# A change to a kernel

A Trainium2 kernel in raw Bass. Each change is traced through the code before it is run; then its result is given, and at the end why.

## The inputs

From the reference program:

~~~python
D_MODEL = 1024
BATCH = 1
SEQ = 1024
DEPTH = 1
DEC_BATCH = 8
DEC_SEQ = 8
PAST_LEN = 1024
PAGE_SIZE = 128
HEAD_DIM = 64
MIX_WIDTH = D_MODEL
N_HEADS = MIX_WIDTH // HEAD_DIM
H_A = N_HEADS // 2
R_A = 4
G_A = H_A // R_A
H_B = N_HEADS - H_A
ROT_DIM = HEAD_DIM // 4
ROPE_THETA = 500000.0
CMP_STRIDE = 16
CMP_LEN = 2 * CMP_STRIDE
CMP_HID = 2 * HEAD_DIM
SLC_BLK = 64
SLC_TOP = 16
N_LOCAL = 2
FORCE_BONUS = 1.0e4
WIN_A = 512
DIL_PAIRS = ((128, 1), (512, 4), (2048, 16))
DIL_MAX = 2048
Q_BLK = 128
WIN_PAD = -(-WIN_A // Q_BLK) * Q_BLK
CONV_W = 3
D_FF = ((8 * D_MODEL // 3 + 255) // 256) * 256
EPS = 1e-6
TINY = 1e-30
SCALE = HEAD_DIM ** -0.5
SPLITS = (H_A * HEAD_DIM, 2 * G_A * HEAD_DIM, 2 * G_A * HEAD_DIM, 2 * G_A * HEAD_DIM, 3 * H_A, H_B * HEAD_DIM, 2 * H_B * HEAD_DIM)
IN_DIM = sum(SPLITS)
kernel_name = 'hybrid_nsa_dilated_convglu_step'
~~~

The reference program's inputs, by name, type and shape:

~~~text
x_prompt: float32 [1, 1024, 1024]
x_sample: float32 [8, 8, 1024]
cache_cmp: float32 [80, 128, 2, 2, 64]
cache_slc: float32 [80, 128, 2, 2, 64]
state_win: float32 [8, 512, 2, 2, 64]
state_dil: float32 [8, 1024, 2, 8, 64]
state_conv: float32 [8, 2, 2816]
page_table: int32 [8, 8]
g_attn: float32 [1024]
w_in: float32 [1024, 2840]
gq_a: float32 [64]
gk_cmp: float32 [64]
gk_slc: float32 [64]
gk_win: float32 [64]
gq_b: float32 [64]
gk_b: float32 [64]
pe_cmp_k: float32 [32, 64]
w1_cmp_k: float32 [2048, 128]
w2_cmp_k: float32 [128, 64]
pe_cmp_v: float32 [32, 64]
w1_cmp_v: float32 [2048, 128]
w2_cmp_v: float32 [128, 64]
w_o: float32 [1024, 1024]
g_ffn: float32 [1024]
w_gate: float32 [1024, 2816]
w_up: float32 [1024, 2816]
conv_w: float32 [3, 2816]
conv_b: float32 [2816]
w_down: float32 [2816, 1024]
~~~

## The kernel

This version passes the check below. Parts that the changes do not touch are left out, as marked.

~~~python
from contextlib import ExitStack
import numpy as np
import concourse.bass as bass
from concourse import mybir
F32 = mybir.dt.float32
F32R = mybir.dt.float32r
I32 = mybir.dt.int32
ALU = mybir.AluOpType
ACT = mybir.ActivationFunctionType
AX = mybir.AxisListType.X
P = 128
D = 1024
SEQ = 1024
DB = 8
DT = 8
PAST = 1024
NS = DB * DT
E = 64
HA = 8
HB = 8
GA = 2
RA = HA // GA
# ... lines 23 to 27 left out
PAGES = PAST // PAGE
# ... lines 29 to 32 left out
NCMP = PAST // CMP_STRIDE - 1
KC = D // P
TILES = SEQ // P
TOK = SEQ + NS
BIG = 1.0e30
CLAMP = 1.0e20
# ... lines 39 to 41 left out
        self.eng, self.sem, self.n, self.i, self.per = eng, sem, 0, None, 0
    def value(self):
        return self.n if self.i is None else self.i * self.per + self.n
    def step(self, ins):
        self.n += 1
        ins.then_inc(self.sem, 1)
        self.eng.wait_ge(self.sem, self.value())
    def enter(self, i, per, first=0):
# ... lines 50 to 74 left out
    src = t["state_win"][:, DT:WIN].rearrange("b s c g e -> b (s c g e)").rearrange("b (p n) -> b p n", p=rows // 8)
    dst = o["win_sample"][:, 0:rows].rearrange("b s c g e -> b (s c g e)").rearrange("b (p n) -> b p n", p=rows // 8)
# ... lines 77 to 83 left out
        sem = lambda name: ctx.enter_context(nc.semaphore(name))
# ... lines 85 to 138 left out
        def loop_tiles(eng, body, chain=None, per=0):
# ... lines 140 to 384 left out
    mult = sum(((delta >= 0) & (delta <= w) & (delta % d == 0)).astype(np.float64) for w, d in ((128, 1), (512, 4), (2048, 16)))
    return np.where(mult > 0, -np.log(np.maximum(mult, 1.0)), BIG).astype(np.float32)
NBLK = PAST // SLC_BLK
KD = 6
KDW = KD * P
SDW = KDW + NS
SWW = WIN + NS
# ... lines 392 to 439 left out
    sample = np.concatenate([s_dil, n_dil[:, NS - DT:], s_win, n_causal[:, NS - DT:], s_zero, blocks, overlap, same, n_dil, n_causal], 1)
# ... lines 441 to 448 left out
    k.smask = sb("k_smask", [P, S_ALL])
# ... lines 450 to 461 left out
    sem = lambda name: ctx.enter_context(nc.semaphore(name))
# ... lines 463 to 469 left out
    b.vc = sb("a_vc", [NS, DB, P])
# ... lines 471 to 473 left out
    b.vn_new = sb("a_vn_new", [NS, 2, P])
# ... lines 475 to 479 left out
    b.q_in = [sem(f"a_q_in{k}") for k in range(2)]
    b.kv_in = [sem(f"a_kv_in{k}") for k in range(2)]
    b.kdk_in, b.kdv_in = sem("a_kdk_in"), sem("a_kdv_in")
# ... lines 483 to 486 left out
        self.sp, self.t, self.b = sp, t, b
# ... lines 488 to 492 left out
        src = (self.qb if p < HB else self.qa)[:, :, p % 8 * E:(p % 8 + 1) * E]
# ... lines 494 to 503 left out
        dst, done = ((self.b.kd_k, self.b.kdk_in), (self.b.kd_v, self.b.kdv_in))[c]
# ... lines 505 to 511 left out
def prepare(nc, t, o, scratch, const, b):
# ... lines 513 to 515 left out
    with ExitStack() as ctx:
        sb = lambda name, shape, dt=F32: ctx.enter_context(nc.sbuf_tensor(name, shape, dt))
        sem = lambda name: ctx.enter_context(nc.semaphore(name))
# ... lines 519 to 527 left out
        turned = [ctx.enter_context(nc.psum_tensor(f"c_turned{k}", [P, 512], F32)) for k in range(4)]
        hidden = [ctx.enter_context(nc.psum_tensor(f"c_hidden{k}", [P, 2, 4, NS], F32)) for k in range(2)]
# ... lines 530 to 533 left out
        t_filled = sem("c_t_filled")
        t_evac = [sem(f"c_t_evac{k}") for k in range(4)]
        pe_done, pe_copied, hid_done, hid_read, tanh_in, tanh_done, gelu_done, kv_done, kv_read, kv_out, gates_up, zeroed, vchain = (
            sem("c_" + x) for x in ("pe_done", "pe_copied", "hid_done", "hid_read", "tanh_in", "tanh_done", "gelu_done", "kv_done", "kv_read",
                                    "kv_out", "gates_up", "zeroed", "vchain"))
        block = ctx.enter_context(nc.Block())
        first = 4
        chunk = lambda m, n: first + 8 * m + n
        def width(m):
            return P if m < PROMPT else NS
# ... lines 544 to 753 left out
ORDER_D = [("d", 7), ("d", 6), ("d", 1), ("d", 0), ("sd", 0), ("d", 5), ("d", 4), ("d", 3), ("d", 2)]
ORDER_N = [("l", 7), ("l", 6), ("c", 0), ("w", 7), ("w", 6), ("sc", 0), ("l", 1), ("l", 0), ("w", 1), ("w", 0), ("l", 5), ("l", 4), ("w", 5), ("w", 4),
           ("sl", 0), ("l", 3), ("l", 2), ("w", 3), ("w", 2), ("sw", 0)]
ND, NN = len(ORDER_D), len(ORDER_N)
PASSES = HB + HA
UNITS = [(k, p, j) for p in range(PASSES) for k, j in (ORDER_D if p < HB else ORDER_N)]
NU = len(UNITS)
UNIT = {u: n for n, u in enumerate(UNITS)}
LAG_T, LAG_V = 3, 4
STAGES = NU + LAG_V + 2
# ... lines 764 to 766 left out
def key_blocks(kind, j):
    return (max(0, j - WIN // P), j + 1) if kind == "w" else (0, j + 1)
# ... lines 769 to 780 left out
    turn = {s: [] for s in range(-1, STAGES)}
# ... lines 782 to 819 left out
def prompt_chunks(u):
    kind, p, j = UNITS[u]
    if kind == "c":
        return 2
    a, z = key_blocks(kind, j)
    return -(-(z - a) // 4)
def chunk_plan(turn):
    chunk, parts = {}, {}
# ... lines 828 to 835 stand in the diff
            if kind in "dlwc":
# ... lines 837 to 839 left out
            else:
                for n in range(1 if kind == "sc" else 2):
# ... lines 842 to 851 stand in the diff
        if kind in "dlw" and j % 2 == 0:
            job[kind, p, j] = len(job)
# ... lines 854 to 860 stand in the diff
PS_ALL = 7 * P + P
ROWS = {"sd": P, "sc": NS, "sl": NS, "sw": NS}
WIDTH = {"sd": SDW, "sc": NCMP, "sl": PAST + NS, "sw": SWW}
def attend(nc, t, o, scratch, const, b, past_out):
# ... lines 865 to 870 stand in the diff
        sem = lambda name: ctx.enter_context(nc.semaphore(name))
# ... lines 872 to 882 left out
        e_ring = sb("l_e", [P, E_SLOTS, E_W])
# ... lines 884 to 888 left out
        pS = sb("l_pS", [P, PS_ALL])
        so = sb("l_so", [P, P])
        nmin = sb("l_nmin", [P, E_SLOTS])
        nmin2 = sb("l_nmin2", [NS, 1])
        total = sb("l_total", [P, E_SLOTS])
        rtot = sb("l_rtot", [P, E_SLOTS])
        c_min = sb("l_c_min", [P, TILES])
        c_sum = sb("l_c_sum", [P, TILES])
        sel = sb("l_sel", [NS, 3, NBLK])
        selm = sb("l_selm", [NS, 2])
        oa_s = sb("l_oa_s", [P, RA * DT])
        oT_s = sb("l_oT_s", [P, 8, NS])
        kd_flat = b.kd_k[:].rearrange("p j n -> p (j n)")
        ks_k, ks_v = (kd_flat[:, x * SEQ:(x + 1) * SEQ].rearrange("p (a n) -> p a n", a=PAGES) for x in range(2))
# ... lines 903 to 931 stand in the diff
        def last_job(m):
            if m < HB:
                return JOB["d", m, 2]
            return JOB["l" if m % 2 == 0 else "w", HB + RA * ((m - HB) // 2) + RA - 1, 2]
        last_score = lambda m: UNIT["d", m, 2] if m < HB else UNIT["l" if m % 2 == 0 else "w", HB + RA * ((m - HB) // 2) + RA - 1, 2]
        BEFORE = {m: max([x for x in range(m) if slot_of(x) == slot_of(m)], default=None) for m in range(12)}
# ... lines 938 to 942 left out
        unit_at = lambda s, lag: s - lag if 0 <= s - lag < NU else None
        sample = lambda u: UNITS[u][0][0] == "s"
# ... lines 945 to 948 left out
        def _(sp):
# ... lines 950 to 968 left out
            for s in stages():
# ... lines 970 to 1002 left out
                if s == base(HB):
                    done(sp, masked, UNIT["d", HB - 1, 2])
                    sp.dma_start(masks[:, 0:SEQ], t["masks"][:, M_SLC:M_SLC + SEQ]).then_inc(mask_in, 16)
                if p > 0 and at == LAG_V + 1:
                    store(p - 1)
                if s < NU and p >= HB and at in (7, 17):
# ... lines 1009 to 1015 stand in the diff
            sp.wait_ge(oT_out, 16)
            sp.wait_ge(win_out, 16)
        @block.gpsimd
        def _(pool):
            ch = Chain(pool, pool_c)
            for x in (pT_hi, pT_lo):
                for k in range(2):
# ... lines 1023 to 1039 stand in the diff
                kind, p, j = UNITS[u]
                k = u % E_SLOTS
                done(pool, rt_ready, u)
                if kind == "c":
                    e = e_ring[:, k, 0:TILES * NS].rearrange("p (a n) -> p a n", n=NS)
                    nc.gpsimd.tensor_tensor(e, e, c_sum[:].unsqueeze(2).to_broadcast([P, TILES, NS]), ALU.mult).then_inc(normed, 1)
                    return
                if sample(u):
                    r, w = ROWS[kind], WIDTH[kind]
                    e, rt = e_ring[0:r, k, 0:w], rtot[0:r, k:k + 1]
                    if kind == "sd":
                        nc.gpsimd.tensor_scalar(e, e, rt, 1.0, ALU.mult, ALU.mult).then_inc(normed, 1)
                    elif kind == "sc":
                        ch.step(nc.gpsimd.tensor_scalar(e_ring[0:r, k, NS:NS + w], e, rt, b.gate_s[:, sample_of(p), 0:1], ALU.mult, ALU.mult))
                        nc.gpsimd.tensor_scalar(e, e, rt, 1.0, ALU.mult, ALU.mult).then_inc(normed, 1)
                    else:
                        g = 1 if kind == "sl" else 2
                        nc.gpsimd.tensor_scalar(e, e, rt, b.gate_s[:, sample_of(p), g:g + 1], ALU.mult, ALU.mult).then_inc(normed, 1)
# ... lines 1058 to 1061 left out
                nc.gpsimd.tensor_scalar(e, e, rtot[:, k:k + 1], g, ALU.mult, ALU.mult).then_inc(normed, 1)
            for s in stages():
                p, at = pass_at(s)
# ... lines 1065 to 1070 stand in the diff
                    done(pool, masked, UNIT["sd", p - 1, 0])
                    x = S_ND + NS - DT - p * DT
                    nc.gpsimd.tensor_copy(smask[:, KDW:SDW], smask[:, x:x + NS]).then_inc(tails, 1)
                if at == 0 and p > HB:
                    done(pool, masked, UNIT["sw", p - 1, 0])
# ... lines 1076 to 1082 stand in the diff
        def _(pe):
# ... lines 1084 to 1096 stand in the diff
                    if j == 7:
                        emptied(pe, *Q_CHUNKS(p), *K_CHUNKS(m))
                    a, z = key_blocks(kind, j)
                    lhs = qT[p % 2][:, j * P:(j + 1) * P]
                    for c in range(a * P, z * P, 512):
                        w = min(512, z * P - c)
                        dst = out[:, c - a * P:c - a * P + w]
                        nc.tensor.matmul(dst, lhs, kB[slot_of(m)][:, c:c + w], start=True, stop=False)
                        last = nc.tensor.matmul(dst, lhs, kA[slot_of(m)][:, c:c + w], start=False, stop=True)
                    last.then_inc(s_filled, 1)
                elif kind == "c":
                    g = (p - HB) // RA
                    emptied(pe, ("C", g))
                    for k in range(TILES):
                        lhs, dst = qT[p % 2][:, k * P:(k + 1) * P], out[:, k * NS:(k + 1) * NS]
                        nc.tensor.matmul(dst, lhs, kc_AB[:, g, 1, :], start=True, stop=False)
                        last = nc.tensor.matmul(dst, lhs, kc_AB[:, g, 0, :], start=False, stop=True)
                    last.then_inc(s_filled, 1)
                elif kind == "sd":
                    emptied(pe, *(("kd", p, n) for n in range(KD)))
                    for c in range(0, SDW, 512):
                        w = min(512, SDW - c)
                        for a in range(4):
                            last = nc.tensor.matmul(out[32 * a:32 * a + 32, c:c + w], b.bd_dil[:, i, a, :], b.kd_T[:, a, c:c + w], start=True, stop=True)
                    last.then_inc(s_filled, 1)
                elif kind == "sc":
                    nc.tensor.matmul(out[0:NS, 0:NCMP], b.bd_nsa[:, i, :], b.kc_T[:, i, 0:NCMP], start=True, stop=True).then_inc(s_filled, 1)
                elif kind == "sl":
                    emptied(pe, *(("ksw", p, n) for n in range(2)))
                    for c in range(0, PAST, 512):
                        last = nc.tensor.matmul(out[0:NS, c:c + 512], b.bd_nsa[:, i, :], ks_T[:, c:c + 512], start=True, stop=True)
                    last.then_inc(s_filled, 1)
                    nc.tensor.matmul(ring("new", u)[0:NS, 0:NS], b.bd_nsa[:, i, :], b.kn_T[:, 0, :], start=True, stop=True).then_inc(t_filled, 1)
                else:
                    emptied(pe, ("ksw", p, 2))
                    nc.tensor.matmul(out[0:NS, 0:WIN], b.bd_nsa[:, i, :], kw_T, start=True, stop=True)
                    nc.tensor.matmul(out[0:NS, WIN:SWW], b.bd_nsa[:, i, :], b.kn_T[:, 1, :], start=True, stop=True).then_inc(s_filled, 1)
            def tr(u):
                kind, p, j = UNITS[u]
                k = u % E_SLOTS
                done(pe, normed, u)
                if kind in "dlw":
                    a, z = key_blocks(kind, j)
                    blocks = list(range(z - 1, a - 1, -1))
                    for n in range(prompt_chunks(u)):
                        dst = ring("tr", u, n)
                        for x, blk in enumerate(blocks[4 * n:4 * n + 4]):
                            last = nc.tensor.transpose(dst[:, x * P:(x + 1) * P], e_ring[:, k, (blk - a) * P:(blk - a + 1) * P], ident[:])
                        last.then_inc(t_filled, 1)
                elif kind == "c":
                    for n in range(2):
                        dst = ring("tr", u, n)
                        for x in range(4):
                            last = nc.tensor.transpose(dst[0:NS, x * P:(x + 1) * P], e_ring[:, k, (4 * n + x) * NS:(4 * n + x + 1) * NS], ident[:])
                        last.then_inc(t_filled, 1)
                elif kind == "sc":
                    dst = ring("tr", u, 0)
                    for x in range(2):
                        last = nc.tensor.transpose(dst[0:NCMP, x * NS:(x + 1) * NS], e_ring[0:NS, k, x * NS:x * NS + NCMP], ident[0:NS, 0:NS])
                    last.then_inc(t_filled, 1)
                else:
                    r, w = ROWS[kind], WIDTH[kind]
                    per = 4 if kind == "sd" else 8 if kind == "sl" else 4
                    for n in range(2):
                        dst = ring("tr", u, n)
                        for x, c in enumerate(range(n * per * P, w if n else per * P, P)):
                            cw = min(P, w - c)
                            last = nc.tensor.transpose(dst[0:cw, x * r:(x + 1) * r], e_ring[0:r, k, c:c + cw], ident[0:r, 0:r])
                        last.then_inc(t_filled, 1)
            def pv(u):
                kind, p, j = UNITS[u]
                i = sample_of(p)
                if kind in "dlw":
                    if j % 2:
                        return
                    n, m = JOB[kind, p, j], load_of(kind, p)
# ... lines 1173 to 1185 stand in the diff
                        nc.tensor.matmul(o_ps[:, 0:2 * P], vc_split[:, (p - HB) // RA, :], pc[:, j * P:(j + 2) * P], start=False, stop=False)
                    v = v_split[slot_of(m)]
# ... lines 1188 to 1191 left out
                    last.then_inc(pv_done, 1)
                    return
                if kind == "c":
                    return
# ... lines 1196 to 1203 stand in the diff
                                lhs, rhs = pS[:, k * P + 32 * a:k * P + 32 * a + 32], b.kd_v[:, k, a * P:(a + 1) * P]
                            else:
                                lhs, rhs = pS[0:NS, k * P + 32 * a:k * P + 32 * a + 32], b.vd_new[:, a * P:(a + 1) * P]
# ... lines 1207 to 1252 stand in the diff
                elif kind == "ot":
                    emptied(pe, ("pv", UNIT["sd", p, 0]))
                    dst = ring(*e)
                    last = nc.tensor.transpose(dst[:, 0:P], so[:], ident[:])
                elif kind == "sel1":
                    emptied(pe, ("tr", UNIT["sc", p, 0], 0))
                    dst = ring(*e)
                    at = PS_AT["sc"]
                    last = nc.tensor.matmul(dst[0:NS, 0:NBLK], pS[0:NCMP, at:at + NS], smask[0:NCMP, S_OVER:S_OVER + NBLK], start=True, stop=True)
                else:
                    emptied(pe, ("sel1", p))
# ... lines 1264 to 1284 stand in the diff
            src = t_ps[c % RING]
            filled(eng, *e)
# ... lines 1287 to 1302 left out
            else:
                if p == HB:
                    done(eng, s_filled, UNIT["sd", HB - 1, 0])
# ... lines 1306 to 1312 stand in the diff
            x = 0 if j % 2 else 1
            return JOB[kind, p, j - j % 2] % 2, x + 4 * n, min(4, z - a - 4 * n), j % 2
        def sample_probs(u, n):
            kind = UNITS[u][0]
            at = PS_AT[kind]
# ... lines 1318 to 1336 left out
        @block.scalar
        def _(act):
# ... lines 1339 to 1371 stand in the diff
                if sample(u):
                    r, w = ROWS[kind], WIDTH[kind]
# ... lines 1374 to 1378 left out
            def take_high(u):
                kind, p, j = UNITS[u]
                for n in range(prompt_chunks(u)):
                    src = t_ps[CH["tr", u, n] % RING]
# ... lines 1383 to 1393 stand in the diff
            for kind, n in split_at[-1]:
                split(kind, n)
            for s in stages():
# ... lines 1397 to 1400 left out
                if u is not None:
                    if not sample(u):
                        take_high(u)
                    elif UNITS[u][0] in ("sl", "sd"):
# ... lines 1405 to 1411 stand in the diff
                u = unit_at(s, LAG_V)
                if u is not None and UNITS[u][0] == "sd":
# ... lines 1414 to 1429 stand in the diff
            ch = Chain(dve, dve_c)
            copy = lambda dst, src: nc.vector.tensor_copy(dst, src)
            def mask(dst, src, m, low):
                return nc.vector.tensor_tensor_reduce(out=dst, in0=src, in1=m, scale=1.0, scalar=CLAMP, op0=ALU.add, op1=ALU.min, accum_out=low)
            def low(u):
# ... lines 1435 to 1450 stand in the diff
                    w = TILES * NS
                    e = e_ring[:, k, 0:w]
# ... lines 1453 to 1460 stand in the diff
                         sel[:, 2, :].unsqueeze(2).to_broadcast([r, NBLK, SLC_BLK]), nmin[0:r, k:k + 1]).then_inc(s_min, 1)
# ... lines 1462 to 1478 stand in the diff
                k = u % E_SLOTS
                done(dve, exped, u)
                if kind == "c":
                    e3 = e_ring[:, k, 0:TILES * NS].rearrange("p (a n) -> p a n", n=NS)
# ... lines 1483 to 1488 left out
                    nc.vector.tensor_tensor(c_sum[:], c_sum[:], g, ALU.mult).then_inc(rt_ready, 1)
# ... lines 1490 to 1492 left out
            def take_low(u):
                kind, p, j = UNITS[u]
# ... lines 1495 to 1501 stand in the diff
                        k, x, m, half = probs_at(u, n)
# ... lines 1503 to 1509 stand in the diff
                for n in range(1 if kind == "sc" else 2):
                    if n == 0 and kind in ("sl", "sd"):
                        continue
                    c = CH["tr", u, n]
# ... lines 1514 to 1540 stand in the diff
                filled(dve, *e)
                src = t_ps[c % RING]
                if kind == "ot":
# ... lines 1544 to 1560 stand in the diff
                u = unit_at(s, 0)
# ... lines 1562 to 1580 left out
                u = unit_at(s, LAG_V + 1)
# ... lines 1582 to 1590 stand in the diff
CONV_W = 3
# ... lines 1592 to 1596 left out
def finish(nc, t, o, scratch, past_out):
    with ExitStack() as ctx:
        sem = lambda name: ctx.enter_context(nc.semaphore(name))
# ... lines 1600 to 1641 left out
        py = [ps(f"o_py{k}", [P, D]) for k in range(3)]
        bank = lambda pair, n: pair[:, n * 512:(n + 1) * 512]
# ... lines 1644 to 2014 left out
            def add(i, units):
                for d in units:
                    tile, half = DOWN[d] // 2, DOWN[d] % 2
                    r = P if tile < TILES else NS
                    xs = x[0:r, tile, half * HALF:(half + 1) * HALF]
                    dve.wait_ge(d_filled, i * UNITS_D + (d + 1))
                    nc.vector.tensor_tensor(xs, pd[d % 3][0:r, :], xs, ALU.add).then_inc(d_added, 1)
# ... lines 2022 to 2085 left out
def build(nc, t, o):
    scratch = {n: nc.dram_tensor("scratch_" + n, s, F32, kind="Internal").ap() for n, s in SCRATCH.items()}
    with ExitStack() as outer:
        past_out = outer.enter_context(nc.semaphore("past_out"))
        with ExitStack() as ctx:
            const = shared_constants(nc, t, ctx)
            with ExitStack() as early:
                kd_v = early.enter_context(nc.sbuf_tensor("a_kd_v", [P, KD, 512], F32, side="right"))
# ... lines 2094 to 2103 left out
    masks, smask = tables()
# ... lines 2105 to 2120 left out
~~~

## The check

Each version is built for the chip and then run in the instruction-level simulator with its race detector on. The run must end, and the outputs must be finite and agree with the reference within bounds. A version can fail by a data race, a semaphore race, a deadlock, NaN or inf, wrong values, a read of memory that it has not written, or a refusal by the build. The simulator fills memory that was never written with NaN and refuses most reads of bytes that still belong to an earlier tile. The race detector takes semaphore waits and drains, with what follows from them, as order. Queue order serves between TensorE's matmuls and transposes, except in the row-tile case below; on another engine it does not order a compute instruction's write after an earlier compute instruction's read, whatever the distance. It also counts as data races, when nothing orders them, two engines on one PSUM bank and 32-partition quadrant, reads included; two matmuls from different row tiles of one tiling mode into one bank and quadrant; and two Pool instructions in which different Q7 cores both read or both write the same 16 partitions, the cores being counted from each operand's start partition. A wait on an engine's compute instruction covers its earlier compute instructions. Most reads of SBUF or PSUM bytes last written under another tensor's name are refused, padding included.

## Change 1, to the kernel above

~~~diff
--- before.py
+++ after.py
@@ -828,8 +828,6 @@
     def add(*key):
         chunk[key] = len(chunk)
     for s in range(-1, STAGES):
-        if 0 <= s < NU and UNITS[s][0] == "sl":
-            add("new", s)
         u = s - LAG_T
         if 0 <= u < NU:
             kind = UNITS[u][0]
@@ -842,10 +840,50 @@
                     add("tr", u, n)
         for e in turn[s]:
             add(*e)
+        if s + 1 < NU and UNITS[s + 1][0] == "sl":
+            add("new", s + 1)
         u = s - LAG_V
         if 0 <= u < NU and UNITS[u][0] in ("sd", "sc", "sl", "sw"):
             add("pv", u)
     return chunk, parts
+def by_act(e):
+    if e[0] == "Q" and e[1] > HB:
+        return True
+    if e[0] == "ksw":
+        return e[2] < 2
+    return e[0] in ("Q", "K", "kd", "C") and e[-1] % 2 == 1
+def emptying_plan(turn):
+    taken = {"a": {}, "v": {}}
+    def add(eng, *key):
+        taken[eng][key] = len(taken[eng]) + 1
+    for s in range(-1, STAGES):
+        kind = lambda lag: UNITS[s - lag][0] if 0 <= s - lag < NU else ""
+        if kind(0) == "sl":
+            add("v", "new", s)
+        u = s - LAG_T
+        if kind(LAG_T):
+            n_all = prompt_chunks(u) if kind(LAG_T) in "dlwc" else 1 if kind(LAG_T) == "sc" else 2
+            for n in range(n_all):
+                add("a" if n == 0 and kind(LAG_T) in ("sl", "sd") else "v", "tr", u, n)
+        for e in turn[s]:
+            add("a" if by_act(e) else "v", *e)
+        if kind(LAG_V) in ("sd", "sc", "sl", "sw"):
+            add("a" if kind(LAG_V) == "sd" else "v", "pv", s - LAG_V)
+    return {key: (eng, n) for eng in "av" for key, n in taken[eng].items()}
+def score_banks():
+    def width(u):
+        kind, p, j = UNITS[u]
+        if kind in "dlw":
+            a, z = key_blocks(kind, j)
+            return (z - a) * P
+        return {"c": TILES * NS, "sd": SDW, "sc": NCMP, "sl": PAST, "sw": SWW}[kind]
+    used, at, prior = [-1, -1, -1], {}, {}
+    for u in range(NU):
+        n = -(-width(u) // 512)
+        first = min(range(3 - n + 1), key=lambda x: (max(used[x:x + n]), x))
+        at[u], prior[u] = first, max(used[first:first + n])
+        used[first:first + n] = [u] * n
+    return at, prior
 def pv_jobs():
     job, total = {}, {}
     for u, (kind, p, j) in enumerate(UNITS):
@@ -854,7 +892,7 @@
             if kind in "dw":
                 total[p, j] = len(total)
     return job, total
-RING = 3
+RING = 4
 E_SLOTS = 4
 E_W = SEQ + NS
 PS_AT = {"sd": 0, "sc": 0, "sl": P, "sw": P + 9 * NS}
@@ -865,6 +903,8 @@
     ident, masks, smask = const.ident, const.masks, const.smask
     turn_at, split_at = work_plan()
     CH, PART = chunk_plan(turn_at)
+    OUT = emptying_plan(turn_at)
+    AT = {c: key for key, c in CH.items()}
     JOB, TOTAL = pv_jobs()
     with ExitStack() as ctx:
         sb = lambda name, shape, dt=F32: ctx.enter_context(nc.sbuf_tensor(name, shape, dt))
@@ -903,29 +943,36 @@
         kw_k, kw_v = (kd_flat[:, 2 * SEQ + x * WIN:2 * SEQ + (x + 1) * WIN].rearrange("p (a n) -> p a n", a=WIN // P) for x in range(2))
         kdT_flat = b.kd_T[:].rearrange("p a n -> p (a n)")
         ks_T, kw_T = kdT_flat[:, 0:PAST], kdT_flat[:, PAST:PAST + WIN]
-        s_ps = [ctx.enter_context(nc.psum_tensor(f"l_s{k}", [P, 1024], F32)) for k in range(2)]
+        s_all = ctx.enter_context(nc.psum_tensor("l_s", [P, 3 * 512], F32))
+        S_AT, S_PRIOR = score_banks()
+        s_ps = lambda u: s_all[:, S_AT[u] * 512:min(S_AT[u] * 512 + 1024, 3 * 512)]
         t_ps = [ctx.enter_context(nc.psum_tensor(f"l_t{k}", [P, 512], F32)) for k in range(RING)]
         o_ps = ctx.enter_context(nc.psum_tensor("l_o", [P, 512], F32))
         s_filled, masked, exped, rt_ready, normed = (sem("l_" + x) for x in ("s_filled", "masked", "exped", "rt_ready", "normed"))
         t_filled, hi_done, pv_done, o_copied, o_free = (sem("l_" + x) for x in ("t_filled", "hi_done", "pv_done", "o_copied", "o_free"))
-        t_evac = [sem(f"l_t_evac{k}") for k in range(RING)]
+        taken = {"a": sem("l_taken_by_act"), "v": sem("l_taken_by_dve")}
         ident_made, zeroed, tails = sem("l_ident_made"), sem("l_zeroed"), sem("l_tails")
         q_hi, q_lo, k_hi, k_lo, v_hi, v_lo, c_hi, c_lo = (sem("l_" + x) for x in ("q_hi", "q_lo", "k_hi", "k_lo", "v_hi", "v_lo", "c_hi", "c_lo"))
         sel_ready, dve_c, pool_c = sem("l_sel_ready"), sem("l_dve_c"), sem("l_pool_c")
-        s_min, n_min = sem("l_s_min"), sem("l_n_min")
+        s_min, c_shifted = sem("l_s_min"), sem("l_c_shifted")
         kvc_in, mask_in, ksk_in, ksv_in, kwk_in, kwv_in = (sem("l_" + x) for x in ("kvc_in", "mask_in", "ksk_in", "ksv_in", "kwk_in", "kwv_in"))
         acc_out = [sem(f"l_acc_out{k}") for k in range(2)]
         win_out, oT_out = sem("l_win_out"), sem("l_oT_out")
         block = ctx.enter_context(nc.Block())
+        waited = {}
+        def need(eng, event, value):
+            if waited.get((id(eng), id(event)), 0) < value:
+                waited[id(eng), id(event)] = value
+                eng.wait_ge(event, value)
         def filled(eng, *key):
-            eng.wait_ge(t_filled, CH[key] + 1)
+            need(eng, t_filled, CH[key] + 1)
         def emptied(eng, *keys):
-            for k in range(RING):
-                mine = [CH[x] for x in keys if CH[x] % RING == k]
+            for x in "av":
+                mine = [OUT[key][1] for key in keys if OUT[key][0] == x]
                 if mine:
-                    eng.wait_ge(t_evac[k], max(mine) // RING + 1)
+                    need(eng, taken[x], max(mine))
         def done(eng, event, u):
-            eng.wait_ge(event, u + 1)
+            need(eng, event, u + 1)
         last_q = lambda p: UNIT[ORDER_D[-1][0], p, ORDER_D[-1][1]] if p < HB else UNIT["w", p, 2]
         Q_CHUNKS = lambda p: [("Q", p, n) for n in range(2)]
         K_CHUNKS = lambda m: [("K", m, n) for n in range(4)]
@@ -1009,7 +1056,7 @@
                     done(sp, masked, s)
                     copy_past(sp, t, o, 2 * (p - HB) + (at == 17), past_out)
             store(PASSES - 1)
-            sp.wait_ge(t_evac[CH["pv", UNIT["sw", PASSES - 1, 0]] % RING], CH["pv", UNIT["sw", PASSES - 1, 0]] // RING + 1)
+            emptied(sp, ("pv", UNIT["sw", PASSES - 1, 0]))
             sp.dma_start(scratch["oT"], oT_s[:]).then_inc(oT_out, 16)
             for k in range(2):
                 sp.wait_ge(acc_out[k], 16 * (PASSES // 2))
@@ -1023,17 +1070,17 @@
                     nc.gpsimd.tensor_scalar(x[:, k, 0, 0:P], ident[:], 0.0, 0.0, ALU.mult, ALU.mult).then_inc(zeroed, 1)
             def split(kind, n):
                 if kind == "Q":
-                    pool.wait_ge(q_hi, n + 1)
+                    need(pool, q_hi, n + 1)
                     nc.gpsimd.tensor_tensor(q_split[:, :, E:2 * E], b.q_nat[:, n % 2], q_split[:, :, 0:E].bitcast(F32), ALU.subtract).then_inc(q_lo, 1)
                 elif kind == "K":
-                    pool.wait_ge(k_hi, n + 1)
+                    need(pool, k_hi, n + 1)
                     nc.gpsimd.tensor_tensor(k_split[:, :, E:2 * E], b.kv_nat[:, n % 2, :, 0, :], k_split[:, :, 0:E].bitcast(F32), ALU.subtract).then_inc(k_lo, 1)
                 elif kind == "V":
                     v = v_split[slot_of(n)]
-                    pool.wait_ge(v_hi, n + 1)
+                    need(pool, v_hi, n + 1)
                     nc.gpsimd.tensor_tensor(v[:, :, E:2 * E], b.kv_nat[:, n % 2, :, 1, :], v[:, :, 0:E].bitcast(F32), ALU.subtract).then_inc(v_lo, 1)
                 else:
-                    pool.wait_ge(c_hi, n + 1)
+                    need(pool, c_hi, n + 1)
                     nc.gpsimd.tensor_tensor(c_split[:, n, E:2 * E], b.kvc_nat[0:NS, n, 0, :], c_split[:, n, 0:E].bitcast(F32), ALU.subtract)
                     nc.gpsimd.tensor_tensor(vc_split[:, n, E:2 * E], b.kvc_nat[:, n, 1, :], vc_split[:, n, 0:E].bitcast(F32), ALU.subtract).then_inc(c_lo, 1)
             def norm(u):
@@ -1065,6 +1112,11 @@
                 u = unit_at(s, 1)
                 if u is not None:
                     norm(u)
+                u = unit_at(s, 0)
+                if u is not None and UNITS[u][0] == "c":
+                    done(pool, masked, u)
+                    e = e_ring[:, u % E_SLOTS, 0:TILES * NS].rearrange("p (a n) -> p a n", n=NS)
+                    nc.gpsimd.tensor_tensor(e, e, c_min[:].unsqueeze(2).to_broadcast([P, TILES, NS]), ALU.subtract).then_inc(c_shifted, 1)
                 for kind, n in split_at[s]:
                     split(kind, n)
                 if at == 0 and 0 < p < HB:
@@ -1076,7 +1128,7 @@
                     x = S_NC + NS - DT - (p - HB) * DT
                     nc.gpsimd.tensor_copy(smask[:, S_SW + WIN:S_SW + SWW], smask[:, x:x + NS]).then_inc(tails, 1)
                 if s == base(HB) + LAG_V:
-                    pool.wait_ge(pv_done, JOB["d", HB - 1, 2] + 1)
+                    need(pool, pv_done, JOB["d", HB - 1, 2] + 1)
                     for x in (pT_hi, pT_lo):
                         nc.gpsimd.tensor_scalar(x[:, 1, 5, P:2 * P], ident[:], 0.0, 0.0, ALU.mult, ALU.mult).then_inc(zeroed, 1)
         @block.tensor
@@ -1084,13 +1136,13 @@
             def ring(*key):
                 c = CH[key]
                 if c >= RING:
-                    pe.wait_ge(t_evac[c % RING], c // RING)
+                    emptied(pe, AT[c - RING])
                 return t_ps[c % RING]
             def qk(u):
                 kind, p, j = UNITS[u]
-                out = s_ps[u % 2]
-                if u >= 2:
-                    done(pe, masked, u - 2)
+                out = s_ps(u)
+                if S_PRIOR[u] >= 0:
+                    done(pe, masked, S_PRIOR[u])
                 i = sample_of(p)
                 if kind in "dlw":
                     m = load_of(kind, p)
@@ -1173,13 +1225,13 @@
                     blocks = pair_blocks(kind, j)
                     emptied(pe, *(("tr", UNIT[kind, p, x], q) for x in (j + 1, j) for q in range(prompt_chunks(UNIT[kind, p, x]))))
                     if j == 6:
-                        pe.wait_ge(v_lo, m + 1)
-                        pe.wait_ge(zeroed, 6 if kind == "w" else 4)
+                        need(pe, v_lo, m + 1)
+                        need(pe, zeroed, 6 if kind == "w" else 4)
                     first = kind != "w"
                     if first:
                         g = TOTAL[p, j]
                         if g:
-                            pe.wait_ge(o_free, g)
+                            need(pe, o_free, g)
                     else:
                         c = UNIT["c", p, 0]
                         emptied(pe, ("tr", c, 0), ("tr", c, 1))
@@ -1196,8 +1248,13 @@
                 emptied(pe, *(("tr", u, q) for q in range(1 if kind == "sc" else 2)))
                 dst = ring("pv", u)
                 at = PS_AT[kind]
+                def groups(lhs, rhs, first, last):
+                    for g in range(GA):
+                        ins = nc.tensor.matmul(dst[g * E:(g + 1) * E, 0:RA * DT], lhs[:, g * E:(g + 1) * E], rhs[:, g * RA * DT:(g + 1) * RA * DT],
+                                               start=first, stop=last)
+                    return ins
                 if kind == "sd":
-                    pe.wait_ge(b.kdv_in, 48 * (i + 1))
+                    need(pe, b.kdv_in, 48 * (i + 1))
                     for k in range(KD + 1):
                         for a in range(4):
                             if k < KD:
@@ -1207,46 +1264,46 @@
                             last = nc.tensor.matmul(dst[32 * a:32 * a + 32, 0:P], lhs, rhs, start=(k == 0), stop=(k == KD))
                     last.then_inc(t_filled, 1)
                 elif kind == "sc":
-                    nc.tensor.matmul(dst[:, 0:NS], b.vc[0:NCMP, i, :], pS[0:NCMP, at + NS:at + 2 * NS], start=True, stop=True).then_inc(t_filled, 1)
+                    groups(b.vc[0:NCMP, i, :], pS[0:NCMP, at + NS:at + 2 * NS], True, True).then_inc(t_filled, 1)
                 else:
                     if kind == "sl":
-                        pe.wait_ge(ksv_in, 16 * PAGES * (i + 1))
+                        need(pe, ksv_in, 16 * PAGES * (i + 1))
                         v, m, x = ks_v, PAGES, 0
                     else:
-                        pe.wait_ge(kwv_in, 16 * (i + 1))
+                        need(pe, kwv_in, 16 * (i + 1))
                         v, m, x = kw_v, WIN // P, 1
                     for k in range(m):
-                        nc.tensor.matmul(dst[:, 0:NS], v[:, k, :], pS[:, at + k * NS:at + (k + 1) * NS], start=(k == 0), stop=False)
-                    nc.tensor.matmul(dst[:, 0:NS], b.vn_new[:, x, :], pS[0:NS, at + m * NS:at + (m + 1) * NS], start=False, stop=True).then_inc(t_filled, 1)
+                        groups(v[:, k, :], pS[:, at + k * NS:at + (k + 1) * NS], k == 0, False)
+                    groups(b.vn_new[:, x, :], pS[0:NS, at + m * NS:at + (m + 1) * NS], False, True).then_inc(t_filled, 1)
             def extra(e):
                 kind, p = e[0], e[1]
                 i = sample_of(p)
                 if kind == "Q":
-                    pe.wait_ge(q_lo, p + 1)
+                    need(pe, q_lo, p + 1)
                     dst = ring(*e)
                     for k in range(4):
                         last = nc.tensor.transpose(dst[:, k * P:(k + 1) * P].bitcast(F32R), q_split[:, 4 * e[2] + k, :], ident_r[:])
                 elif kind == "K":
-                    pe.wait_ge(k_lo, p + 1)
+                    need(pe, k_lo, p + 1)
                     dst = ring(*e)
                     x = e[2] // 2 * E
                     for k in range(4):
                         last = nc.tensor.transpose(dst[:, k * P:(k + 1) * P].bitcast(F32R), k_split[:, e[2] % 2 * 4 + k, x:x + 2 * E], ident_r[:])
                 elif kind == "C":
-                    pe.wait_ge(c_lo, p + 1)
+                    need(pe, c_lo, p + 1)
                     dst = ring(*e)
                     for k in range(2):
                         last = nc.tensor.transpose(dst[:, k * NS:(k + 1) * NS].bitcast(F32R), c_split[:, p, k * E:k * E + 2 * E], ident_r[0:NS, 0:NS])
                 elif kind == "kd":
-                    pe.wait_ge(b.kdk_in, 48 * (i + 1))
+                    need(pe, b.kdk_in, 48 * (i + 1))
                     dst = ring(*e)
                     for a in range(4):
                         last = nc.tensor.transpose(dst[:, a * P:(a + 1) * P], b.kd_k[:, e[2], a * P:(a + 1) * P], ident[:])
                 elif kind == "ksw":
                     if e[2] < 2:
-                        pe.wait_ge(ksk_in, 16 * PAGES * (i + 1))
+                        need(pe, ksk_in, 16 * PAGES * (i + 1))
                     else:
-                        pe.wait_ge(kwk_in, 16 * (i + 1))
+                        need(pe, kwk_in, 16 * (i + 1))
                     dst = ring(*e)
                     for k in range(4):
                         last = nc.tensor.transpose(dst[:, k * P:(k + 1) * P], ks_k[:, 4 * e[2] + k, :] if e[2] < 2 else kw_k[:, k, :], ident[:])
@@ -1264,21 +1321,19 @@
                     dst = ring(*e)
                     last = nc.tensor.matmul(dst[0:NS, 0:NBLK], smask[0:NS, S_SAME:S_SAME + NS], sel[:, 0, :], start=True, stop=True)
                 last.then_inc(t_filled, 1)
-            pe.wait_ge(ident_made, 1)
+            need(pe, ident_made, 1)
             for s in stages():
-                u = unit_at(s, 0)
-                if u is not None:
-                    qk(u)
                 u = unit_at(s, LAG_T)
                 if u is not None:
                     tr(u)
                 for e in turn_at[s]:
                     extra(e)
+                u = unit_at(s + 1, 0)
+                if u is not None:
+                    qk(u)
                 u = unit_at(s, LAG_V)
                 if u is not None:
                     pv(u)
-        def by_act(e):
-            return e[0] in ("Q", "K", "kd", "ksw", "C") and e[-1] % 2 == 1
         def copy_out(eng, copy, e):
             kind, p = e[0], e[1]
             c = CH[e]
@@ -1306,7 +1361,7 @@
                 else:
                     done(eng, s_filled, UNIT["sl" if e[2] < 2 else "sw", p - 1, 0])
                 dst, src = (ks_T[:, e[2] * 512:(e[2] + 1) * 512] if e[2] < 2 else kw_T), src[:]
-            copy(dst, src).then_inc(t_evac[c % RING], 1)
+            copy(dst, src).then_inc(taken[OUT[e][0]], 1)
         def probs_at(u, n):
             kind, p, j = UNITS[u]
             a, z = key_blocks(kind, j)
@@ -1339,33 +1394,35 @@
             copy = lambda dst, src: nc.scalar.activation(dst, src, ACT.Copy)
             def split(kind, n):
                 if kind == "Q":
-                    act.wait_ge(b.q_in[n % 2], 16 * (n // 2 + 1))
+                    need(act, b.q_in[n % 2], 16 * (n // 2 + 1))
                     if n > 0:
                         filled(act, "Q", n - 1, 1)
                     copy(q_split[:, :, 0:E], b.q_nat[:, n % 2]).then_inc(q_hi, 1)
                 elif kind == "K":
-                    act.wait_ge(b.kv_in[n % 2], 32 * (n // 2 + 1))
+                    need(act, b.kv_in[n % 2], 32 * (n // 2 + 1))
                     if n > 0:
                         filled(act, "K", n - 1, 3)
                     copy(k_split[:, :, 0:E], b.kv_nat[:, n % 2, :, 0, :])
                     copy(k_split[:, :, 2 * E:3 * E], b.kv_nat[:, n % 2, :, 0, :]).then_inc(k_hi, 1)
                 elif kind == "V":
                     if BEFORE[n] is not None:
-                        act.wait_ge(pv_done, last_job(BEFORE[n]) + 1)
+                        need(act, pv_done, last_job(BEFORE[n]) + 1)
                     if n == 11:
                         filled(act, "pv", UNIT["sd", HB - 1, 0])
-                    act.wait_ge(b.kv_in[n % 2], 32 * (n // 2 + 1))
+                    need(act, b.kv_in[n % 2], 32 * (n // 2 + 1))
                     copy(v_split[slot_of(n)][:, :, 0:E], b.kv_nat[:, n % 2, :, 1, :]).then_inc(v_hi, 1)
                 else:
-                    act.wait_ge(kvc_in, 16 * 2 * GA)
+                    need(act, kvc_in, 16 * 2 * GA)
                     copy(c_split[:, n, 0:E], b.kvc_nat[0:NS, n, 0, :])
                     copy(c_split[:, n, 2 * E:3 * E], b.kvc_nat[0:NS, n, 0, :])
                     copy(vc_split[:, n, 0:E], b.kvc_nat[:, n, 1, :]).then_inc(c_hi, 1)
             def exp(u):
                 kind, p, j = UNITS[u]
                 k = u % E_SLOTS
-                done(act, masked, u)
-                if kind == "c":
+                if kind != "c":
+                    done(act, masked, u)
+                else:
+                    need(act, c_shifted, p - HB + 1)
                     e = e_ring[:, k, 0:TILES * NS]
                     nc.scalar.activation(e, e, ACT.Exp, scale=-1.0).then_inc(exped, 1)
                     return
@@ -1383,11 +1440,9 @@
                     filled(act, "tr", u, n)
                     if kind == "c":
                         if n == 0 and p > HB:
-                            act.wait_ge(pv_done, JOB["w", p - 1, 2] + 1)
+                            need(act, pv_done, JOB["w", p - 1, 2] + 1)
                         copy(pc[0:NS, n * 512:(n + 1) * 512], src[0:NS, :]).then_inc(hi_done, 1)
                         continue
-                    if n == 0 and j % 2 and JOB[kind, p, j - 1] >= 2:
-                        act.wait_ge(pv_done, JOB[kind, p, j - 1] - 1)
                     k, x, m, half = probs_at(u, n)
                     copy(pT_hi[:, k, x:x + m, half * P:(half + 1) * P], src[:, 0:m * P].rearrange("p (a n) -> p a n", n=P)).then_inc(hi_done, 1)
             copy(ident_r[:], ident[:]).then_inc(ident_made, 1)
@@ -1405,7 +1460,7 @@
                         sample_before(act, u)
                         filled(act, "tr", u, 0)
                         dst, w, r = sample_probs(u, 0)[0]
-                        copy(dst, t_ps[CH["tr", u, 0] % RING][0:r, 0:w]).then_inc(t_evac[CH["tr", u, 0] % RING], 1)
+                        copy(dst, t_ps[CH["tr", u, 0] % RING][0:r, 0:w]).then_inc(taken["a"], 1)
                 for e in turn_at[s]:
                     if by_act(e):
                         copy_out(act, copy, e)
@@ -1414,16 +1469,16 @@
                     if UNITS[u][1] > 0:
                         filled(act, "ot", UNITS[u][1] - 1)
                     filled(act, "pv", u)
-                    copy(so[:], t_ps[CH["pv", u] % RING][:, 0:P]).then_inc(t_evac[CH["pv", u] % RING], 1)
+                    copy(so[:], t_ps[CH["pv", u] % RING][:, 0:P]).then_inc(taken["a"], 1)
                 if s >= 0:
                     for kind, n in split_at[s]:
                         split(kind, n)
                 u = unit_at(s, LAG_V + 1)
                 if u is not None and UNITS[u][0] in "dw" and UNITS[u][2] % 2 == 0:
                     kind, p, j = UNITS[u]
-                    act.wait_ge(pv_done, JOB[kind, p, j] + 1)
+                    need(act, pv_done, JOB[kind, p, j] + 1)
                     if TOTAL[p, j]:
-                        act.wait_ge(o_free, TOTAL[p, j])
+                        need(act, o_free, TOTAL[p, j])
                     copy(o_low[:], o_ps[E:2 * E, 0:2 * P]).then_inc(o_copied, 1)
         @block.vector
         def _(dve):
@@ -1435,16 +1490,12 @@
                 kind, p, j = UNITS[u]
                 k = u % E_SLOTS
                 done(dve, s_filled, u)
-                if u >= E_SLOTS:
-                    v = u - E_SLOTS
-                    n = prompt_chunks(v) if not sample(v) else 1 if UNITS[v][0] == "sc" else 2
-                    filled(dve, "tr", v, n - 1)
-                src = s_ps[u % 2]
+                src = s_ps(u)
                 if kind in "dlw":
                     a, z = key_blocks(kind, j)
                     w = (z - a) * P
                     if kind == "l" and p == HB and j == 7:
-                        dve.wait_ge(mask_in, 16)
+                        need(dve, mask_in, 16)
                     end = M_CMP - SEQ if kind == "w" else SEQ
                     mask(e_ring[:, k, 0:w], src[:, 0:w], masks[:, end - w:end], nmin[:, k:k + 1]).then_inc(masked, 1)
                 elif kind == "c":
@@ -1453,8 +1504,7 @@
                     e3 = e.rearrange("p (a n) -> p a n", n=NS)
                     ch.step(nc.vector.tensor_tensor(e, src[:, 0:w], masks[:, M_CMP - SEQ:M_CMP - SEQ + w], ALU.add))
                     ch.step(nc.vector.tensor_reduce(c_min[:], e3, AX, ALU.min))
-                    ch.step(nc.vector.tensor_scalar(c_min[:], c_min[:], CLAMP, None, ALU.min))
-                    nc.vector.tensor_tensor(e3, e3, c_min[:].unsqueeze(2).to_broadcast([P, TILES, NS]), ALU.subtract).then_inc(masked, 1)
+                    nc.vector.tensor_scalar(c_min[:], c_min[:], CLAMP, None, ALU.min).then_inc(masked, 1)
                 elif kind == "sl":
                     r, i = NS, sample_of(p)
                     mask(e_ring[0:r, k, 0:PAST].rearrange("p (b c) -> p b c", c=SLC_BLK), src[0:r, 0:PAST].rearrange("p (b c) -> p b c", c=SLC_BLK),
@@ -1462,17 +1512,17 @@
                     x = S_NC + NS - DT - i * DT
                     c = CH["new", u]
                     filled(dve, "new", u)
-                    mask(e_ring[0:r, k, PAST:PAST + NS], t_ps[c % RING][0:r, 0:NS], smask[0:r, x:x + NS], nmin2[:]).then_inc(t_evac[c % RING], 1)
-                    dve.wait_ge(s_min, i + 1)
+                    mask(e_ring[0:r, k, PAST:PAST + NS], t_ps[c % RING][0:r, 0:NS], smask[0:r, x:x + NS], nmin2[:]).then_inc(taken["v"], 1)
+                    need(dve, s_min, i + 1)
                     emptied(dve, ("new", u))
                     nc.vector.tensor_tensor(nmin[0:r, k:k + 1], nmin[0:r, k:k + 1], nmin2[:], ALU.min).then_inc(masked, 1)
                 else:
                     r, w = ROWS[kind], WIDTH[kind]
                     m0 = {"sd": 0, "sw": S_SW, "sc": S_ZERO}[kind]
                     if kind == "sd" and p > 0:
-                        dve.wait_ge(tails, p)
+                        need(dve, tails, p)
                     if kind == "sw" and p > HB:
-                        dve.wait_ge(tails, HB - 1 + p - HB)
+                        need(dve, tails, HB - 1 + p - HB)
                     mask(e_ring[0:r, k, 0:w], src[0:r, 0:w], smask[0:r, m0:m0 + w], nmin[0:r, k:k + 1]).then_inc(masked, 1)
             def ratio(u):
                 kind, p, j = UNITS[u]
@@ -1495,7 +1545,7 @@
                 for n in range(prompt_chunks(u)):
                     c = CH["tr", u, n]
                     src = t_ps[c % RING]
-                    dve.wait_ge(hi_done, PART[u, n] + 1)
+                    need(dve, hi_done, PART[u, n] + 1)
                     if kind == "c":
                         ins = nc.vector.tensor_tensor(pc[NS:P, n * 512:(n + 1) * 512], src[0:NS, :], pc[0:NS, n * 512:(n + 1) * 512].bitcast(F32), ALU.subtract)
                     else:
@@ -1503,7 +1553,7 @@
                         hs = slice(half * P, (half + 1) * P)
                         ins = nc.vector.tensor_tensor(pT_lo[:, k, x:x + m, hs], src[:, 0:m * P].rearrange("p (a n) -> p a n", n=P),
                                                       pT_hi[:, k, x:x + m, hs].bitcast(F32), ALU.subtract)
-                    ins.then_inc(t_evac[c % RING], 1)
+                    ins.then_inc(taken["v"], 1)
             def take_sample(u):
                 kind, p, j = UNITS[u]
                 sample_before(dve, u)
@@ -1514,27 +1564,25 @@
                     filled(dve, "tr", u, n)
                     if kind == "sd" and n == 1:
                         copy(pS[:, 512:KD * P], t_ps[c % RING][:, 0:2 * P])
-                        copy(pS[0:NS, KD * P:KD * P + P], t_ps[c % RING][0:NS, 2 * P:3 * P]).then_inc(t_evac[c % RING], 1)
+                        copy(pS[0:NS, KD * P:KD * P + P], t_ps[c % RING][0:NS, 2 * P:3 * P]).then_inc(taken["v"], 1)
                         continue
                     dst, w, r = sample_probs(u, n)[0]
-                    copy(dst, t_ps[c % RING][0:r, 0:w]).then_inc(t_evac[c % RING], 1)
+                    copy(dst, t_ps[c % RING][0:r, 0:w]).then_inc(taken["v"], 1)
             def out_sample(u):
                 kind, p, j = UNITS[u]
                 i = sample_of(p)
                 c = CH["pv", u]
                 filled(dve, "pv", u)
                 src = t_ps[c % RING]
-                for g in range(2):
-                    hp = slice(g * E, (g + 1) * E)
-                    v = src[hp, g * 32:(g + 1) * 32]
-                    if kind == "sc":
-                        ins = copy(oa_s[hp, :], v)
-                    elif kind == "sl":
-                        ins = nc.vector.tensor_tensor(oa_s[hp, :], v, oa_s[hp, :], ALU.add)
-                    else:
-                        ins = nc.vector.tensor_tensor(oT_s[hp, 0:4, i * DT:(i + 1) * DT], v.rearrange("p (a c) -> p a c", c=DT),
-                                                      oa_s[hp, :].rearrange("p (a c) -> p a c", c=DT), ALU.add)
-                ins.then_inc(t_evac[c % RING], 1)
+                v = src[:, 0:RA * DT]
+                if kind == "sc":
+                    ins = copy(oa_s[:], v)
+                elif kind == "sl":
+                    ins = nc.vector.tensor_tensor(oa_s[:], v, oa_s[:], ALU.add)
+                else:
+                    ins = nc.vector.tensor_tensor(oT_s[:, 0:4, i * DT:(i + 1) * DT], v.rearrange("p (a c) -> p a c", c=DT),
+                                                  oa_s[:].rearrange("p (a c) -> p a c", c=DT), ALU.add)
+                ins.then_inc(taken["v"], 1)
             def choose(e):
                 kind, p = e[0], e[1]
                 c = CH[e]
@@ -1544,17 +1592,17 @@
                     for g in range(2):
                         hp = slice(g * E, (g + 1) * E)
                         ins = copy(oT_s[hp, 4:8, p * DT:(p + 1) * DT], src[hp, 0:P].rearrange("p (a q) -> p a q", q=32)[:, :, g * DT:(g + 1) * DT])
-                    ins.then_inc(t_evac[c % RING], 1)
+                    ins.then_inc(taken["v"], 1)
                 elif kind == "sel1":
-                    copy(sel[:, 0, :], src[0:NS, 0:NBLK]).then_inc(t_evac[c % RING], 1)
+                    copy(sel[:, 0, :], src[0:NS, 0:NBLK]).then_inc(taken["v"], 1)
                 else:
-                    copy(sel[:, 1, :], src[0:NS, 0:NBLK]).then_inc(t_evac[c % RING], 1)
+                    copy(sel[:, 1, :], src[0:NS, 0:NBLK]).then_inc(taken["v"], 1)
                     emptied(dve, e)
                     free = slice(1, NBLK - 1)
                     blk = smask[0:NS, S_BLK:S_BLK + NBLK]
                     ch.step(nc.vector.tensor_reduce(selm[:, 0:1], sel[:, 1, free], AX, ALU.min))
-                    ch.step(nc.vector.tensor_scalar(sel[:, 1, free], sel[:, 1, free], selm[:, 0:1], None, ALU.is_equal))
-                    ch.step(nc.vector.tensor_tensor(sel[:, 1, free], sel[:, 1, free], blk[:, free], ALU.mult))
+                    ch.step(nc.vector.scalar_tensor_tensor(out=sel[:, 1, free], in0=sel[:, 1, free], scalar=selm[:, 0:1], in1=blk[:, free],
+                                                           op0=ALU.is_equal, op1=ALU.mult))
                     ch.step(nc.vector.tensor_reduce(selm[:, 1:2], sel[:, 1, free], AX, ALU.max))
                     ch.step(nc.vector.tensor_scalar(sel[:, 2, :], blk, selm[:, 1:2], BIG, ALU.is_equal, ALU.mult))
             for s in stages():
@@ -1582,9 +1630,9 @@
                 if u is not None and UNITS[u][0] in "dw" and UNITS[u][2] % 2 == 0:
                     kind, p, j = UNITS[u]
                     n = TOTAL[p, j]
-                    dve.wait_ge(o_copied, n + 1)
+                    need(dve, o_copied, n + 1)
                     if j == 6 and p >= 2:
-                        dve.wait_ge(acc_out[p % 2], 16 * (p // 2))
+                        need(dve, acc_out[p % 2], 16 * (p // 2))
                     nc.vector.tensor_tensor(acc[p % 2 * E:(p % 2 + 1) * E, j * P:(j + 2) * P], o_ps[0:E, 0:2 * P], o_low[:], ALU.add).then_inc(o_free, 1)
 CHUNKS = DFF // P
 PAIRS = CHUNKS // 2
~~~

### Trace

1. Hunks, in order.
   - `chunk_plan` moves `("new", s+1)` between the turn chunks and `pv`.
   - New: `by_act` (global), `emptying_plan`, `score_banks`.
   - `RING` goes from 3 to 4. `s_ps` becomes slices of a three-bank `l_s`.
   - `t_evac[k]` becomes `taken["a"]` and `taken["v"]`, and `need` drops repeated waits.
   - Pool takes the "c" subtraction (`c_shifted`).
   - PE issues `qk(s+1)` before `pv(s-4)`.
   - `pv` for sc, sl and sw writes two 64-partition groups (`groups`).
   - Act loses a `pv_done` wait, and `low` loses its `filled "tr"` wait.
   - `out_sample` becomes one instruction per unit. `choose` fuses two steps into `scalar_tensor_tensor`.

2. PSUM space. Before: 2x2 score banks + 3 ring + 1 `l_o` = 8 banks. After: 3 + 4 + 1 = 8. It fits exactly.

3. Chunk order against PE order. PE per stage: `tr(s-3)`, extras, `qk(s+1)` (which takes `ring("new", u)`), `pv(s-4)`. The plan adds tr, turn, new(s+1), pv. They agree, so `t_filled` at `CH+1` still names the right chunk. At s=-1 PE does `turn[-1]` then `qk(0)`. Relative to the old stream only `qk(u)` and `pv(u-5)` changed places.

4. Score banks by hand.
   - Unit 0 (d7, 1024 columns) takes banks 0-1, prior -1. Unit 1 (d6, 896) sees max(used)=0 at x=0 and x=1 and picks 0, prior 0. Unit 2 (d1, 256) takes bank 2, prior -1. Unit 3 (d0, 128) takes bank 2 again only if it is oldest: used = [1,1,2], so bank 0, prior 1.
   - sd is 832, sw 576 and sl 1024 (two banks each); c is 512 (one).
   - A start of 2 is possible only for one bank, and the slice end is clipped to 1536. Pieces of 512 stay bank-aligned.
   - Does `masked` at the maximum prior cover the other bank's older user? `masked` rises once per unit in DVE order, so yes.

5. Is `masked` for "c" raised before all PSUM reads finish? The read of `src` is inside `ch.step(...)`, which waits for itself, and the increment sits two instructions later. Banks are free by then.

6. Pool's new subtraction. It waits `masked`, then writes `e_ring` slot u%4 from `e` and `c_min`, both SBUF, both at partition 0. Act's `exp` waits `c_shifted` at `p - HB + 1`, one increment per pass. Pool's later `norm` on that slot follows `rt_ready`, which follows `exped`. The next write of `c_min` on DVE comes a pass later, after DVE waited `exped` for this unit, so the Pool read is ordered before it.

7. Could that create a cycle? Act `exp(c)` now needs Pool, which first does `norm(s-1)`, needing `rt_ready(s-1)`. A cycle needs DVE to take transposed chunks of the same stage before `ratio(s-1)`, and Act to run `exp` before `take_high`. The DVE stage order is in left-out lines 1562-1580 and Act's in 1397-1400, so this is not decided by what is printed. No printed line shows the cycle.

8. Removed wait in `low`: can DVE overwrite `e_ring` slot u%4 while PE still transposes unit u-4? `qk(u)` issues in stage u-1 after `tr(u-4)`, which is that stage's first item. DVE waits `s_filled` u+1, and the check lets a wait cover PE's earlier instructions. Middle trip u=40: `tr(36)` at stage 39 precedes `qk(40)` at stage 39. Closed.

9. Removed Act wait: can Act overwrite `pT_hi[J%2]` while `pv` of job J-2 reads it? `pv` of even unit u' is at stage u'+4, `tr(u)` of the odd unit at stage u+3, so u' <= u-2 is needed. Pass D: job 5/4 starts at index 5 with J-2 ending at 1; job 3/2 at 7 with 3; the next pass's 7 at 9 with 6; its 1 at 11 with 8. In ORDER_N a whole pair always lies between, so the gap is at least 3. `filled(act, "tr", u, 0)` therefore covers it. DVE's read of `pT_hi` was awaited by that `pv` through `emptied`. Closed.

10. Do the `taken` counts match the real increment order? Act: tr n=0 of sl/sd, turn items by `by_act`, then `so` for sd; the plan lists the same. DVE: `new` inside `low`, first in the stage (`u = unit_at(s, 0)`), then tr, turn, pv in the plan; the calls' order is in left-out lines, and the old chunk order had the same sequence. A tr chunk of d/l/w/c is counted by DVE's `take_low`, which waited `hi_done`, so Act's read of that bank is inside the count.

11. `ring`: `emptied(pe, AT[c-4])` names the chunk that used the same bank before. Both counters are cumulative on in-order engines and never cleared, so `need` may skip a wait already met by the same engine. For "new", PE waits for a chunk already filled at that stage or earlier; Act (in the last pass DVE) reaches its taking without `pv(s-4)` by the plan order.

12. `groups`: g=0 writes `dst[0:64, 0:32]`, g=1 `dst[64:128, 0:32]`, with lhs columns g*64 and rhs columns g*32. The old read took `src[hp, g*32:(g+1)*32]`, the same products. Do the interleaved `start` flags harm each other? The Trainium skill's PSUM page states that clearing covers the bank times the quadrants written; the groups hold quadrants 0-1 and 2-3, so no. All row tiles start at partition 0, so no different row tiles meet in one quadrant. `out_sample` reads `src[:, 0:32]`, all written by both groups.

13. `oa_s`: sc writes, sl reads and writes nine units later, sw reads. Between them PE waited DVE counts past the sc chunk for ring reuse, and DVE then waited `t_filled`. Ordered.

14. `by_act` moves ksw 0,1 and Q of p>HB to Act. `copy_out` waits `s_filled` of the last reader, printed for ksw; those reads had waited on the earlier writers through `emptied`, so a change of writer engine is ordered.

15. `scalar_tensor_tensor`: (sel is_equal selm) mult blk, all SBUF from partition 0, fp32; `selm` is awaited by `ch.step`. Same value as the two old steps, and legal on DVE. The dropped name `n_min` has no printed use.

16. Weighing. The riskiest accesses are the `e_ring` and `pT_hi` writes that lost their waits. `qk(u)` after `tr(u-4)` with `s_filled` closes the first, and `filled(act, "tr", u, 0)` after the older `pv` closes the second. What remains is the unseen stage order around `c_shifted`, a possible deadlock that no printed line supports. The forecast is that the version passes.

Verdict before the run: it passes the check (chance of passing: 82 in 100).

### Result

The version passed the check. It also gave the right result on a Trainium2 chip.

## Why change 1 passed

A near version failed with a data race:

~~~text
PsumBankConflict: PSUM bank conflict (core 0): DVE READ(l_t0) and the earlier PE WRITE(l_t0) both use PSUM bank 3, partitions 0-31, and nothing orders them: the earlier instruction is PE instruction #3514 and engine DVE is only synchronized with PE instructions through #3513.
Prior Instruction I-9784 :  PE Matmult wait:S[l_taken_by_act]>=73 out=[dt.float32@l_t0_set:[[512, 64], [1, 64]]] in=[dt.float32@a_kn_T_set:[[128, 128], [1, 64]], dt.float32@a_bd_nsa_set:[[512, 128], [1, 64]]] start_tensor_calc=True stop_tensor_calc=True tile_size=(128, 64) tile_position=(0, 0)  update:S[l_t_filled]++1
[cut]
~~~

From that version to this one:

~~~diff
--- before.py
+++ after.py
@@ -829,6 +829,4 @@
         chunk[key] = len(chunk)
     for s in range(-1, STAGES):
-        if 0 <= s < NU and UNITS[s][0] == "sl":
-            add("new", s)
         u = s - LAG_T
         if 0 <= u < NU:
@@ -843,4 +841,6 @@
         for e in turn[s]:
             add(*e)
+        if s + 1 < NU and UNITS[s + 1][0] == "sl":
+            add("new", s + 1)
         u = s - LAG_V
         if 0 <= u < NU and UNITS[u][0] in ("sd", "sc", "sl", "sw"):
@@ -1327,9 +1327,9 @@
                 if u is not None:
                     tr(u)
-                u = unit_at(s, 0)
+                for e in turn_at[s]:
+                    extra(e)
+                u = unit_at(s + 1, 0)
                 if u is not None:
                     qk(u)
-                for e in turn_at[s]:
-                    extra(e)
                 u = unit_at(s, LAG_V)
                 if u is not None:
~~~

The change could most easily have broken where PE's issue order meets the chunk numbers. `filled` waits `t_filled` at `CH[key] + 1`, a plain count, so it names the right chunk only if PE fills chunks in the order in which `chunk_plan` numbers them. Here PE issues `tr(u)`, the `extra(e)` items, `qk` of `unit_at(s + 1, 0)`, then `pv(u)`. The plan numbers tr, the turn items, `add("new", s + 1)`, then pv. The two agree.

The near version shows what that agreement prevents. It still numbered `("new", s)` first in the stage, while PE issued `tr(u)` before `qk(u)`. The increment of a transpose chunk then met DVE's wait for "new". The message names the Matmult that reads `a_kn_T` and writes `l_t0`, PE #3514, which is the "new" matmul. DVE was ordered only through #3513, likely the last score matmul that raises `s_filled`. DVE therefore read bank 3, partitions 0-31, with nothing ordering that read against the write.

The rule that a count names a chunk only in fill order comes from the code. The bank rule stands in the check, and the Trainium skill's PSUM page agrees.

The trace in hindsight. The forecast was right. Step 3 decided it: it compared the plan's order with PE's order and found them equal, which is the one thing the near version got wrong. Step 14 is false in "moves ksw 0,1 and Q of p>HB to Act": the old `by_act` already gave Act every odd index, so only ksw 0 and Q chunk 0 of p>HB move. Step 16 named the `e_ring` and `pT_hi` writes as riskiest; both are closed by steps 8 and 9, but the near version's fault lay in the numbering of step 3. Steps 7 and 10 rested on left-out stage loops of DVE, and step 7 also on Act's; the pass settles the possible `c_shifted` cycle and the DVE taking order for this build.

To carry over. When a change reorders the producer's issue in a kernel where one counting semaphore stands for numbered chunks, compare the numbering loop with the issue loop item by item, including items issued for the next stage.
